# A change to a kernel

A Trainium2 kernel in raw Bass. Each change is traced through the code before it is run; then its result is given, and at the end why.

## The inputs

From the reference program:

~~~python
D_MODEL = 1024
BATCH = 1
SEQ = 512
DEPTH = 1
DEC_BATCH = 8
DEC_SEQ = 8
PAST_LEN = 4096
PAGE_SIZE = 128
MIX_WIDTH = D_MODEL
ML_WIDTH = MIX_WIDTH // 2
ML_HEADS = 4
ML_HD = ML_WIDTH // ML_HEADS
ML_CHUNK = 64
CONV_W = 4
RW_WIDTH = MIX_WIDTH - ML_WIDTH
RW_HD = 64
RW_HEADS = RW_WIDTH // RW_HD
DECAY_LORA = 64
AAA_LORA = 64
GATE_LORA = 128
PEER_HEADS = 8
N_KEYS = 128
N_EXPERTS = N_KEYS * N_KEYS
PEER_QDIM = 256
PEER_TOPK = 16
PEER_BLOCK = 128
NORM_EPS = 1e-6
ML_NORM_EPS = 1e-6
GN_EPS = RW_HD * 1e-5
M_INIT = -1e30
ML_COLS = 4 * ML_WIDTH + 2 * ML_HEADS
RW_COLS = 3 * RW_WIDTH + DECAY_LORA + AAA_LORA + GATE_LORA
IN_COLS = ML_COLS + RW_COLS
kernel_name = 'hymba_mlstm_rwkv7_peer_step'
~~~

The reference program's inputs, by name, type and shape:

~~~text
x_prompt: float32 [1, 512, 1024]
x_sample: float32 [8, 8, 1024]
state_mlstm_C: float32 [1, 8, 4, 128, 128]
state_mlstm_n: float32 [1, 8, 4, 128]
state_mlstm_m: float32 [1, 8, 4]
state_mlstm_conv: float32 [1, 8, 3, 1024]
state_rwkv_S: float32 [1, 8, 8, 64, 64]
state_rwkv_shift: float32 [1, 8, 1792]
norm_mix_g: float32 [1, 1024]
w_in: float32 [1, 1024, 3848]
ml_conv_w: float32 [1, 4, 1024]
ml_conv_b: float32 [1, 1024]
ml_b_i: float32 [1, 4]
ml_b_f: float32 [1, 4]
ml_norm_g: float32 [1, 512]
rw_mu: float32 [1, 1792]
rw_w0: float32 [1, 512]
rw_w2: float32 [1, 64, 512]
rw_a0: float32 [1, 512]
rw_a2: float32 [1, 64, 512]
rw_g2: float32 [1, 128, 512]
rw_k_k: float32 [1, 512]
rw_k_a: float32 [1, 512]
rw_r_k: float32 [1, 8, 64]
rw_gn_g: float32 [1, 512]
rw_gn_b: float32 [1, 512]
w_out: float32 [1, 1024, 1024]
norm_ffn_g: float32 [1, 1024]
peer_w_q: float32 [1, 1024, 2048]
peer_sub_keys: float32 [1, 8, 2, 128, 128]
peer_u: float32 [1, 16384, 1024]
peer_v: float32 [1, 16384, 1024]
norm_final_g: float32 [1024]
~~~

## The kernel

This version passes the check below. Parts that the changes do not touch are left out, as marked.

~~~python
import concourse.bass as bass
from concourse import mybir
from contextlib import ExitStack
import math
D = 1024
SEQ = 512
NB, NS = 8, 8
SAMP = NB * NS
NT = SEQ + SAMP
KD = D // 128
MLH = 4
NE = 128 * 128
PT = SEQ // 128
TILES = [(t * 128, 128) for t in range(PT)] + [(SEQ, SAMP)]
DS = SEQ - 64
FTILES = [(0, 128), (128, 128), (256, 128), (384, 64), (DS, 128)]
# ... lines 17 to 22 left out
HEADS, TOPK = 8, 16
GE = 4
EG = NE // 128 // GE
# ... lines 26 to 41 stand in the diff
HN = NT // 2
NEG = -1.0e30
ML_END = 2056
# ... lines 45 to 51 left out
def hybrid_step(nc, xT_d, x_d, par_d, small_d, conv0_d, shift0_d, cn0_d, s0_d, w_in, w2_d, a2_d, g2_d,
# ... lines 53 to 56 left out
    u32 = mybir.dt.uint32
# ... lines 58 to 60 left out
    AX = mybir.AxisListType
    ctx = ExitStack()
    with ctx:
        def sb(name, shape, dt=f32, scope=ctx):
            return scope.enter_context(nc.sbuf_tensor(name, shape, dt))
        def sem(name):
            return ctx.enter_context(nc.semaphore(name))
        bank = [ctx.enter_context(nc.psum_tensor(f"bank{i}", [128, 512], f32)) for i in range(8)]
# ... lines 69 to 72 left out
        mixT = sb("mixT", [128, KD, NT], scope=mix_sc)
        mix_sc.close()
        xlo = sb("xlo", [128, KD, NT], f32r)
# ... lines 76 to 150 left out
        X = {n: sb("rw_" + n, [128, NT], scope=rwk) for n in
# ... lines 152 to 171 left out
        PHS = [sb(f"PHS{i}", [128, 8, 64], scope=rwk) for i in range(2)]
# ... lines 173 to 178 left out
        gate = sb("gate", [128, 5, HEADS * TOPK], scope=pe_sc)
# ... lines 180 to 186 left out
        u_raw = sb("u_raw", [128, 2, KD, GU * 128], scope=pe_sc)
        u_lo = sb("u_lo", [128, 2, KD, GU * 128], f32r, scope=pe_sc)
# ... lines 189 to 193 left out
        xfT = mixT
        first = ExitStack()
# ... lines 196 to 198 left out
        u_hi = sb("u_hi", [128, 2, KD, GU * 128], f32r, scope=first)
        xhi = sb("xhi", [128, KD, DS], f32r, scope=first)
        sb("gap0", [128, KD * 64], scope=first)
        sub_sc = ExitStack()
        subT = sb("subT", [128, 16, 128], scope=sub_sc)
        sub_sc.close()
        actb = sb("actb", [128, 2, GU, DS], scope=first)
        sb("gap1", [128, 2 * GU * 64], scope=first)
        early = ExitStack()
        qT = sb("qT", [128, 16, NT], scope=early)
# ... lines 209 to 211 left out
        sqs = sb("sqs", [128, D], scope=norms)
# ... lines 213 to 215 left out
        gst = sb("gst", [128, 2, 128, GC], scope=first)
        hot_b = sb("hot_b", [128, 8, 128, 2], bf16, scope=first)
        hot_a = sb("hot_a", [128, 2, 2, 3, 128, 2], bf16, scope=first)
        hot_e = sb("hot_e", [128, 4, 128, 2], bf16, scope=first)
        lanes = sb("lanes", [128, 128, 2], bf16, scope=first)
        hk_ab = sb("hk_ab", [128, 2, 128], bf16, scope=first)
        hk_g = sb("hk_g", [128, 64, 3, 2], bf16, scope=first)
# ... lines 223 to 235 stand in the diff
        ci = sb("ci", [128, HEADS, 16], u32, scope=first)
        cab = sb("cab", [128, 2, HEADS * 16], u32, scope=first)
        cabf = sb("cabf", [128, 2, HEADS * 16], scope=first)
        cpos = sb("cpos", [128, 2, HEADS * 16], bf16, scope=first)
# ... lines 240 to 246 stand in the diff
        wts = sb("wts", [128, 2, GE, DS], scope=second)
        w_hi = sb("w_hi", [128, 2, GE, DS], f32r, scope=second)
        w_lo = sb("w_lo", [128, 2, GE, DS], f32r, scope=second)
        gring = sb("gring", [128, 2, NCH, GE, GC], scope=second)
        rows_v = sb("rows_v", [128, RING, D], scope=second)
# ... lines 252 to 254 left out
        x1_d = nc.dram_tensor("residual_scratch", [NT, D], f32, kind="Internal").ap()
        act_d = nc.dram_tensor("act_scratch", [EG, 128, GE * DS], f32, kind="Internal").ap()
        gate_d = nc.dram_tensor("gate_scratch", [NCH, 128, 128, GC], f32, kind="Internal").ap()
# ... lines 258 to 262 left out
        s_ring = [sem("ring_loaded0"), sem("ring_loaded1")]
        s_x1 = sem("x_loaded")
        s_sub = sem("subkeys_loaded")
        s_v = [sem("v_loaded0"), sem("v_loaded1")]
        s_act = [sem("act_stored0"), sem("act_stored1")]
        s_gst = [sem("gates_stored0"), sem("gates_stored1")]
        s_x1s = sem("residual_stored")
        s_u = [sem("u_loaded0"), sem("u_loaded1")]
        s_grp = [sem("group_loaded0"), sem("group_loaded1")]
        s_row = [sem(f"row_gathered{r}") for r in range(RING)]
# ... lines 273 to 277 left out
        def S(name):
            if name not in held:
                held[name] = sem(name)
            return held[name]
# ... lines 282 to 417 left out
        def _(pool):
            k = [0]
            def link(ins):
                k[0] += 1
                ins.then_inc(c_pool, 1)
                pool.wait_ge(c_pool, k[0])
# ... lines 424 to 486 left out
            link(pool.memset(rst_r[:, 0:SEQ:RCH], 0.0))
            pool.memset(rst_r[:, SEQ:NT:NS], 0.0).then_inc(s_const, 1)
            pool.wait_ge(S("mix_ready"), 8)
# ... lines 490 to 521 stand in the diff
        @block.scalar
        def _(act):
            k = [0]
            def link(ins):
                k[0] += 1
                ins.then_inc(c_act, 1)
                act.wait_ge(c_act, k[0])
            raised = {}
            def own(signal):
                raised[signal.name] = raised.get(signal.name, 0) + 1
                act.wait_ge(signal, raised[signal.name])
# ... lines 533 to 545 left out
            def copy_job(ji):
# ... lines 547 to 549 left out
                if kind == "v":
                    n = TILES[d][1]
                    act.activation(vaug[0:n, d, :, 0:128], bank[b][0:n, :].rearrange("p (h e) -> p h e", h=MLH),
                                   ACT.Copy).then_inc(s_pe, 1)
                elif kind == "g":
                    for dst, r, bias in ((gi, 0, small[:, 0:1]), (gf, 32, small[:, 1:2])):
                        act.activation(dst[:, 0:SEQ], bank[b][r:r + 4, :], ACT.Identity, bias=bias)
                        last = act.activation(dst[:, SEQ:NT], bank[b + 1][r:r + 4, 0:SAMP], ACT.Identity, bias=bias)
                    last.then_inc(s_pe, 1)
# ... lines 559 to 561 left out
                else:
                    ext, lead = (ext_q, 3) if kind == "q" else (ext_r, 1)
                    act.activation(ext[:, d, lead:lead + SEQ], bank[b][:, :], ACT.Copy)
                    act.activation(ext[:, d, lead + SEQ:].rearrange("p (b s) -> p b s", b=NB)[:, :, lead:],
                                   bank[b + 1][:, 0:SAMP].rearrange("p (b s) -> p b s", b=NB), ACT.Copy).then_inc(s_pe, 1)
# ... lines 567 to 578 left out
            def kk_root(p):
                act.wait_ge(S("kk_clamped"), p + 1)
                act.activation(X["t"][:, :], X["t"][:, :], ACT.Sqrt).then_inc(S("kk_norm"), 1)
# ... lines 582 to 603 left out
            for h in range(MLH):
# ... lines 605 to 621 left out
                for c in range(PT):
                    last = act.activation(wv[:, c, :], vaug[:, c, h, :], ACT.Copy, scale=mcol[:, c, 1, h:h + 1])
# ... lines 624 to 647 left out
                for t, (t0, n) in enumerate(TILES):
                    o = 129 * (t % 3)
                    last = act.activation(hs_t[0:n, t, :], bank[2 + t // 3][0:n, o:o + 128], ACT.Identity,
# ... lines 651 to 686 left out
            for p in range(4):
                step, rest = beside(p, prep, post)
                y = XP[p % 2]["y"]
                for tiles in GROUPS:
# ... lines 691 to 701 left out
                    for d in range(nd):
                        c_nv += 1
                        act.wait_ge(S("nv_done"), c_nv)
                        act.activation(NV[d][0:n, 0:ns, :], bank[d][0:n, 128:128 + 64 * ns].rearrange("p (s d) -> p s d", s=ns),
                                       ACT.Copy).then_inc(S("nv_ready"), 1)
                        own(S("nv_ready"))
                    step()
                    for s in range(nst - 1):
                        for d in range(nd):
                            act.wait_ge(S("stage_done"), (c_stg := c_stg + 1))
                            act.activation(XM[d][s % 2][0:n, 0:ns, 0:2, :],
                                           bank[d][0:n, 0:192 * ns].rearrange("p (s a d) -> p s a d", s=ns, a=3)[:, :, 0:2, :],
                                           ACT.Copy).then_inc(S("powers_ready"), 1)
# ... lines 715 to 718 left out
                    if n == 128:
                        for m in range(2):
                            for d in range(nd):
                                c_mg += 1
                                act.wait_ge(S("merge_a"), c_mg)
                                act.activation(TB[d][:, :, :, :].rearrange("p s a d -> p (s a d)"), bank[d][:, 0:256],
                                               ACT.Copy).then_inc(S("merge_b"), 1)
                                own(S("merge_b"))
                            step()
                    for d in range(nd):
                        c_ts += 1
                        act.wait_ge(S("ts_done"), c_ts)
                        act.activation(TS[d][0:n, 0:ns, :, :].rearrange("p s a d -> p (s a d)"), bank[d][0:n, 0:128 * ns],
                                       ACT.Copy).then_inc(S("ts_ready"), 1)
# ... lines 733 to 753 left out
            for t, (t0, n) in enumerate(FTILES):
                act.wait_ge(S("x1_ready"), 6 + t)
                link(act.activation(sqs[0:n, :], x1[0:n, t, :], ACT.Square, accum_out=st[0:n, t, 0:1]))
                act.activation(st[0:n, t, 1:2], st[0:n, t, 0:1], ACT.Sqrt, bias=eps_t[0:n, 0:1], scale=1.0 / D
                               ).then_inc(S("frms_ready"), 1)
                own(S("frms_ready"))
            for t, (t0, n) in enumerate(FTILES):
                act.wait_ge(S("xfT_done"), t + 1)
                for half in range(2):
                    ins = act.activation(xfT[:, 4 * half:4 * half + 4, t0:t0 + n],
# ... lines 764 to 848 stand in the diff
                q = g % 2
                act.wait_ge(s_v[q], i * 16 + 16 * (g // 2 + 1))
                act.wait_ge(S("sum_done"), i * 16 + 8 * (g + 1))
                act.activation(v_hi[:, q, :], v_raw[:, q, :], ACT.Copy).then_inc(S("v_hi_ready"), 1)
                act.wait_ge(S("weights_ready"), i * 2 + (g + 1))
                act.activation(w_hi[:, q, :, :], wts[:, q, :, :], ACT.Copy).then_inc(S("w_hi_ready"), 1)
            with act.Fori(0, EG // 2) as i:
                for q in range(2):
                    split_v(i, q)
            for t, (t0, n) in enumerate(FTILES):
# ... lines 859 to 864 left out
        def _(pe):
# ... lines 866 to 1267 left out
            for t, (t0, n) in enumerate(FTILES):
# ... lines 1269 to 1271 left out
                for kt in range(KD):
                    ins = pe.transpose(bank[4 + 2 * (t % 2) + kt // 4][:, n * (kt % 4):n * (kt % 4) + n],
                                       xf_rows(t)[0:n, 128 * kt:128 * kt + 128], ident[0:n, 0:n])
# ... lines 1275 to 1280 stand in the diff
                if j >= 2:
                    pe.wait_ge(S("qT_ready"), j - 1)
                b = 2 * (j % 2)
                for kt in range(KD):
                    lhsT = wring[:, pp % 2, kt, 128 * (j % 4):128 * (j % 4) + 128]
# ... lines 1286 to 1302 stand in the diff
                    pe.wait_ge(S(f"u_lo_ready{q}"), i * (step // 2) + (g // 2 + 1))
                pe.wait_ge(S("dot_banks_free"), i * (GU * step) + (GU * g + e + 1))
                es = slice(128 * e, 128 * e + 128)
                for kt in range(KD):
                    hi, lo = u_hi[:, q, kt, es], u_lo[:, q, kt, es]
                    xh, xl = xhi[:, kt, :], xlo[:, kt, :]
                    for m, (lhsT, rhs) in enumerate(((hi, xh), (hi, xl), (lo, xh))):
                        on = dict(start=kt == 0 and m == 0, stop=kt == KD - 1 and m == 2)
                        ins = mm(bank[b][:, 0:DS], lhsT, rhs[:, 0:DS], **on)
                ins.then_inc(S("dots_done"), 1)
            def gate_quad(i, t, k):
                pe.wait_ge(S("hots_ready"), i * 16 + (32 * t + k + 1))
                pe.wait_ge(S("gmat_copied"), i * 16 + (32 * t + k + 1))
                for j in range(4):
                    for part in range(3):
                        ins = mm(bank[5 + k % 2][:, 128 * j:128 * j + 128], hot_b[:, 2 * (k % 4) + j // 2, :, j % 2],
                                 hot_a[:, k % 2, j // 2, part, :, j % 2], start=part == 0, stop=part == 2)
# ... lines 1320 to 1330 stand in the diff
                n = FTILES[t][1]
# ... lines 1332 to 1348 stand in the diff
            pe.wait_ge(S("sum_banks_free"), 8)
            def sums(i, g, first=False, last=False):
                q = g % 2
                pe.wait_ge(S("w_lo_ready"), i * 2 + (g + 1))
                pe.wait_ge(S("v_lo_ready"), i * 2 + (g + 1))
                for c in range(KD):
                    for e in range(GE):
                        vs = slice(D * e + 128 * c, D * e + 128 * c + 128)
                        hi, lo = v_hi[:, q, vs], v_lo[:, q, vs]
                        for m, (lhsT, rhs) in enumerate(((hi, w_hi), (hi, w_lo), (lo, w_hi))):
                            on = dict(start=first and e == 0 and m == 0, stop=last and e == GE - 1 and m == 2,
# ... lines 1360 to 1376 left out
        def _(dve):
            k = [0]
            def link(ins):
                k[0] += 1
                ins.then_inc(c_dve, 1)
                dve.wait_ge(c_dve, k[0])
            raised = {}
            def own(signal):
                raised[signal.name] = raised.get(signal.name, 0) + 1
                dve.wait_ge(signal, raised[signal.name])
            TT, TS_, STT = dve.tensor_tensor, dve.tensor_scalar, dve.scalar_tensor_tensor
# ... lines 1388 to 1423 left out
            for lo, hi, w in ((0, SEQ, MCH), (SEQ, NT, NS)):
                v = [r[n][:, lo:hi].rearrange("p (c w) -> p c w", w=w) for n in ("W", "Ks", "E1")]
                last = TT(v[0], v[1], v[2][:, :, w - 1:w].to_broadcast([4, (hi - lo) // w, w]), ALU.add)
# ... lines 1427 to 1437 left out
            for h in range(MLH):
                last = TS_(wcolX[:, h, :], seqm[:, :], mcol[0:SAMP, PT, 1, h:h + 1], None, ALU.mult)
            last.then_inc(S("mcol_ready"), 1)
            own(S("mcol_ready"))
            def conv(h):
                for i, ct in enumerate((h, 4 + h)):
                    for part in range(2):
                        for j in range(CW):
# ... lines 1446 to 1452 left out
                            else:
                                last = STT(out=dst, in0=src, scalar=w, in1=dst, op0=ALU.mult, op1=ALU.add)
# ... lines 1455 to 1463 left out
            def shifted(dst, ct):
                for part in range(2):
# ... lines 1466 to 1473 left out
                    last = STT(out=o, in0=d, scalar=pcol("mu", ct), in1=cur, op0=ALU.mult, op1=ALU.add)
# ... lines 1475 to 1477 left out
            def kk_clamp(p, b):
                dve.wait_ge(S("kk_summed"), p + 1)
                for dst, src in zip(main_samp(X["t"]), (bank[b][:, :], bank[b + 1][:, 0:SAMP])):
                    last = TS_(dst, src, 1e-24, None, ALU.max)
# ... lines 1482 to 1490 left out
            def prep(p):
# ... lines 1492 to 1543 left out
                for dst, src, v in zip(main_samp(mixT[:, 4 + p, :]), (bank[4][:, :], bank[5][:, 0:SAMP]), main_samp(P["v"])):
                    last = TT(dst, src, v, ALU.mult)
# ... lines 1546 to 1558 left out
            for h in range(MLH):
# ... lines 1560 to 1583 left out
                for j in range(1, PT + NB):
# ... lines 1585 to 1588 left out
                    else:
                        last = STT(out=cnS[:, j - PT, :], in0=cn0[:, j - PT, h, :], scalar=dec[:, j:j + 1], in1=src,
# ... lines 1591 to 1608 left out
                for t, (t0, n) in enumerate(TILES):
                    o = 129 * (t % 3)
                    last = dve.bn_stats(st6[0:n, t, :], bank[2 + t // 3][0:n, o:o + 128])
# ... lines 1612 to 1632 left out
                for out, src in zip(main_samp(mixT[:, h, :]), (bank[6][:, :], bank[7][:, 0:SAMP])):
                    last = STT(out=out, in0=src, scalar=pcol("ml_g", h), in1=out, op0=ALU.mult, op1=ALU.mult)
# ... lines 1635 to 1687 left out
            for p in range(4):
# ... lines 1689 to 1691 left out
                for tiles in GROUPS:
# ... lines 1693 to 1742 left out
                    if n == 128:
                        for m in range(2):
                            for d in range(nd):
# ... lines 1746 to 1751 left out
                                TT(XM[d][(nst + m) % 2][:, :, 2, :], bank[d][:, 0:128].rearrange("p (s j) -> p s j", s=2),
                                   XM[d][(nst - 1 + m) % 2][:, :, 2, :], ALU.add).then_inc(S("merged"), 1)
# ... lines 1754 to 1756 left out
                    for tp in range(ns):
# ... lines 1758 to 1760 left out
                        if n == 128:
# ... lines 1762 to 1765 left out
                            for c in range(2):
# ... lines 1767 to 1769 left out
                                last = TT(pv_[:, :, c, :], src[:, :, 3, :], ev[:, :, c].unsqueeze(2).to_broadcast([128, 2, 64]),
                                          ALU.mult)
                        else:
# ... lines 1773 to 1775 left out
                            last = TT(PHS[q][:, :, :], bank[3][:, :].rearrange("p (c d) -> p c d", c=NB),
                                      EpE[:, p, 8:16].unsqueeze(2).to_broadcast([128, NB, 64]), ALU.mult)
                        last.then_inc(S("gh_copied"), 1)
# ... lines 1779 to 1786 left out
            for half in range(2):
                for t, (t0, n) in enumerate(FTILES):
# ... lines 1789 to 1791 left out
                    TT(x1[0:n, t, cs], bank[jj % 6][0:n, :], x1[0:n, t, cs], ALU.add).then_inc(S("x1_ready"), 1)
                    own(S("x1_ready"))
            dve.wait_ge(s_sub, 32)
# ... lines 1795 to 1804 left out
            def top16(val, ind, src, tmp):
                link(dve.max(val[:, 0:8], src))
                link(dve.max_index(ind[:, 0:8], val[:, 0:8], src))
                link(dve.match_replace(tmp, val[:, 0:8], src, -3.0e38))
                link(dve.max(val[:, 8:16], tmp))
                link(dve.max_index(ind[:, 8:16], val[:, 8:16], tmp))
            def split_u(g):
                dve.wait_ge(S("u_hi_ready"), g + 1)
                TT(u_lo[:, g % 2, :, :], u_raw[:, g % 2, :, :], u_hi[:, g % 2, :, :].bitcast(f32), ALU.subtract
                   ).then_inc(S(f"u_lo_ready{g % 2}"), 1)
            def sample_dot(s):
# ... lines 1816 to 1821 stand in the diff
                if pos == 1:
                    link(dve.tensor_copy(lanes[:, :, :], io128[:, :].unsqueeze(2).to_broadcast([128, 128, 2])))
# ... lines 1824 to 1827 left out
                link(TT(r, g, g0, ALU.subtract))
                link(dve.tensor_copy(g1, r))
                link(TT(g2_, r, g1, ALU.subtract))
                for k in range(n // 4):
                    quad = t0 // 4 + k
                    s = 2 * (quad % 4)
                    if k % 2 == 0:
                        both = [hk_ab[:, a, 4 * k:4 * k + 8].rearrange("p (r j) -> p r j", j=2).unsqueeze(2)
                                .to_broadcast([128, 4, 128, 2]) for a in range(2)]
                        every = lanes[:, :, :].unsqueeze(1).to_broadcast([128, 4, 128, 2])
                        if quad >= 4:
                            dve.wait_ge(S("gmat_done"), quad - 2)
                        TT(hot_b[:, s:s + 4, :, :], every, both[1], ALU.is_equal)
                        if quad:
                            dve.wait_ge(S("hots_ready"), quad)
                        link(TT(hot_e[:, :, :, :], every, both[0], ALU.is_equal))
                    if quad >= 2:
                        dve.wait_ge(S("gmat_done"), quad - 1)
                    rows_e = hot_e[:, 2 * (k % 2):2 * (k % 2) + 2, :, :]
# ... lines 1847 to 1882 stand in the diff
                link(dve.tensor_copy(cabf[0:n, :, :], cab[0:n, :, :]))
                a_, b_ = cabf[0:n, 0, :], cabf[0:n, 1, :]
                link(STT(out=a_, in0=b_, scalar=-12.0, in1=a_, op0=ALU.add, op1=ALU.max))
                dve.tensor_copy(cpos[0:n, 0, :], a_)
                link(TS_(b_, a_, 4.0, 48.0, ALU.mult, ALU.add))
# ... lines 1888 to 1915 stand in the diff
            dve.sem_inc(S("sum_banks_free"), 8)
            dve.wait_ge(S("sample_acts"), 1)
            link(TT(sdot[:, :], sdot[:, :], gate[:, 4, :], ALU.mult))
            def sample_add(s):
                dve.wait_ge(s_row[s % RING], 16 * ((SLOTS + s) // RING + 1))
                if s:
                    dve.wait_ge(S("row_added"), s)
                    STT(out=accS[:, :], in0=rows_v[:, s % RING, :], scalar=sdot[:, s:s + 1], in1=accS[:, :], op0=ALU.mult,
                        op1=ALU.add).then_inc(S("row_added"), 1)
# ... lines 1925 to 1933 left out
            def split_weights(g):
                q = g % 2
                dve.wait_ge(S("w_hi_ready"), g + 1)
                TT(w_lo[:, q, :, :], wts[:, q, :, :], w_hi[:, q, :, :].bitcast(f32), ALU.subtract).then_inc(S("w_lo_ready"), 1)
            def split_v(g):
                q = g % 2
                dve.wait_ge(S("v_hi_ready"), g + 1)
                TT(v_lo[:, q, :], v_raw[:, q, :], v_hi[:, q, :].bitcast(f32), ALU.subtract).then_inc(S("v_lo_ready"), 1)
# ... lines 1942 to 1952 left out
            for c in range(KD):
                dve.wait_ge(S("sum_done"), 2 * KD + 8 * (EG - 1) + c + 1)
                dve.tensor_copy(acc[:, c, 0:DS], bank[c][:, 0:DS]).then_inc(S("sum_banks_free"), 1)
            dve.wait_ge(s_x1, 16 * 11)
            for t, (t0, n) in enumerate(FTILES):
                if t < 4:
                    dve.wait_ge(S("back_done"), t + 1)
                else:
                    dve.wait_ge(S("row_added"), SLOTS)
                for half in range(2):
                    cs = slice(512 * half, 512 * half + 512)
                    more = bank[2 * t + half][0:n, :] if t < 4 else accS[:, cs]
                    last = TT(x1_late[0:n, t, cs], more, x1_late[0:n, t, cs], ALU.add)
                last.then_inc(S("x2_ready"), 1)
# ... lines 1967 to 1979 left out
    I = {k: np.asarray(v) for k, v in inputs.items()}
# ... lines 1981 to 1993 left out
    ins = [("xT", x.T), ("x", x), ("par", par), ("small", small), ("conv0", conv0), ("shift0", shift0), ("cn0", cn0),
           ("s0", s0), ("w_in", I["w_in"][0]), ("w2", I["rw_w2"][0]), ("a2", I["rw_a2"][0]), ("g2", I["rw_g2"][0]),
           ("w_out", I["w_out"][0]), ("gffn", I["norm_ffn_g"][0]), ("gfin", I["norm_final_g"]),
           ("w_q", I["peer_w_q"][0]), ("sub", sub), ("pu", pu), ("pu_rows", I["peer_u"][0]), ("pv", I["peer_v"][0])]
# ... lines 1998 to 2020 left out
~~~

## The check

Each version is built for the chip and then run in the instruction-level simulator with its race detector on. The run must end, and the outputs must be finite and agree with the reference within bounds. A version can fail by a data race, a semaphore race, a deadlock, NaN or inf, wrong values, a read of memory that it has not written, or a refusal by the build. The simulator fills memory that was never written with NaN and refuses most reads of bytes that still belong to an earlier tile.

## Change 1, to the kernel above

~~~diff
--- before.py
+++ after.py
@@ -26,16 +26,15 @@
 GU = 2
 UG = NE // 128 // GU
 ORDER = [4, 0, 1, 2, 3]
-PLAIN = [6, 6, 8, 8, 8]
-GATED = [0, 8, 8, 8, 4]
-DOTS = [0, 0, 15, 15, 14]
-FEED = [0, 2, 4, 6, 8, 11, 15, 15, 15]
-DOT0 = [sum(DOTS[:t]) + 3 * sum(GATED[:t]) for t in range(5)]
-PLAIN0 = [sum(PLAIN[:t]) + sum(GATED[:t]) for t in range(5)]
-GATED0 = [PLAIN0[t] + PLAIN[t] for t in range(5)]
-assert PLAIN0[4] + PLAIN[4] + GATED[4] == UG
+HEAD0 = 12
+GROUPS_OF = [0, 16, 16, 16, 4]
+G0 = [HEAD0 + sum(GROUPS_OF[:t]) for t in range(5)]
+assert G0[4] + GROUPS_OF[4] == UG
+HEAD_DOTS = 8
+DOTS = [3 if j in (8, 14, 15) else 2 for j in range(16)]
+DOT0 = [HEAD_DOTS + sum(DOTS) * t for t in range(4)]
+assert DOT0[3] + 15 == HEADS * TOPK
 SLOTS = HEADS * TOPK
-assert DOT0[4] + DOTS[4] + 3 * GATED[4] == SLOTS
 RING = 4
 GC = 32
 NCH = DS // GC
@@ -223,13 +222,13 @@
         hk_r = sb("hk_r", [128, 64, 2], scope=first)
         io128 = sb("io128", [128, 128], scope=first)
         hot_sc = ExitStack()
-        hot16 = sb("hot16", [128, 5, 4096], bf16, scope=hot_sc)
+        hot16 = sb("hot16", [128, 4096], bf16, scope=hot_sc)
         hot_sc.close()
-        sca = sb("sca", [128, 5, 2048], scope=first)
+        sca = sb("sca", [128, 3, 2048], scope=first)
         x1 = sca[:, :, :].rearrange("p t n -> p (t n)")[:, 0:5 * D].rearrange("p (t d) -> p t d", t=5)
         sc2 = sb("sc2", [128, 256], scope=first)
-        sv = sb("sv", [128, 16, 16], scope=first)
-        si = sb("si", [128, 16, 16], u32, scope=first)
+        sv = sb("sv", [128, 5, 16, 16], scope=first)
+        si = sb("si", [128, 5, 16, 16], u32, scope=first)
         sif = sb("sif", [128, 2, HEADS, 16, 2], bf16, scope=first)
         lane16 = sb("lane16", [128, 16, 2], bf16, scope=first)
         cv = sb("cv", [128, HEADS, 16], scope=first)
@@ -240,7 +239,7 @@
         isel = sb("isel", [128, 2, HEADS * 16], scope=first)
         mx8 = sb("mx8", [128, 2, HEADS], scope=first)
         first.close()
-        rows_u = [sca[:, ORDER[r // 2], D * (r % 2):D * (r % 2) + D] for r in range(RING)]
+        rows_u = [sca[:, 1 + r // 2, D * (r % 2):D * (r % 2) + D] for r in range(RING)]
         second = ExitStack()
         v_hi = sb("v_hi", [128, 2, GE * D], f32r, scope=second)
         v_lo = sb("v_lo", [128, 2, GE * D], f32r, scope=second)
@@ -490,32 +489,14 @@
             pool.iota(io128[:, :], pattern=[[1, 128]], base=0, channel_multiplier=0,
                       allow_small_or_imprecise_dtypes=True).then_inc(S("iota_ready"), 1)
             pool.wait_ge(S("iota_ready"), 1)
-            def split_u(g):
-                pool.wait_ge(S("u_hi_ready"), g + 1)
-                pool.tensor_tensor(u_lo[:, g % 2, :, :], u_raw[:, g % 2, :, :], u_hi[:, g % 2, :, :].bitcast(f32),
-                                   ALU.subtract).then_inc(S(f"u_lo_ready{g % 2}"), 1)
             def gather(s, dst, rows, used):
                 if s >= RING:
                     pool.wait_ge(S(used), s - RING + 1)
                 pool.indirect_dma_start(dst, None, rows[:, :], bass.IndirectOffsetOnAxis(pick[:, s:s + 1], 0)
                                         ).then_inc(s_row[s % RING], 16)
-            def row_u(s):
-                if s < SLOTS:
-                    gather(s, rows_u[s % RING], pu_rows, "row_used")
-            split_u(0)
-            for pos in range(5):
-                for j, g in enumerate(range(PLAIN0[pos], GATED0[pos])):
-                    split_u(g + 1)
-                    for r in range(FEED[j], FEED[j + 1]):
-                        if r < DOTS[pos]:
-                            row_u(DOT0[pos] + 2 + r)
-                if pos == 1:
-                    pool.wait_ge(S("picked"), 1)
-                    pool.wait_ge(S("routed"), 2)
-                    for s in range(2):
-                        row_u(s)
-                for s in range(DOT0[pos] + DOTS[pos] + 2, DOT0[pos] + DOTS[pos] + 2 + 3 * GATED[pos]):
-                    row_u(s)
+            pool.wait_ge(S("picked"), 1)
+            for s in range(SLOTS):
+                gather(s, rows_u[s % RING], pu_rows, "row_used")
             pool.wait_ge(S("sum_banks_free"), 4)
             for s in range(SLOTS):
                 gather(s, rows_v[:, s % RING, :], pv, "row_added")
@@ -764,85 +745,72 @@
                                          bank[4 + 2 * (t % 2) + half][:, 0:4 * n].rearrange("p (k n) -> p k n", k=4), ACT.Copy)
                 ins.then_inc(S("xfT_ready"), 1)
                 own(S("xfT_ready"))
+            act.activation(xhi[:, :, :], xfT[:, :, 0:DS], ACT.Copy).then_inc(S("xhi_ready"), 1)
             for j in range(16):
                 act.wait_ge(S("qproj_done"), j + 1)
                 b = 2 * (j % 2)
                 act.activation(qT[:, j, 0:HN], bank[b][:, 0:HN], ACT.Copy)
                 act.activation(qT[:, j, HN:NT], bank[b + 1][:, 0:HN], ACT.Copy).then_inc(S("qT_ready"), 1)
-            act.wait_ge(s_x1s, 16 * 5)
-            for pos, t in enumerate(ORDER):
-                n = FTILES[t][1]
-                act.wait_ge(S("scores_done"), pos + 1)
-                for b in range(4):
-                    ins = act.activation(sca[0:n, t, 512 * b:512 * b + 512], bank[4 + b][0:n, :], ACT.Copy)
-                ins.then_inc(S("scores_ready"), 1)
-                own(S("scores_ready"))
-            act.activation(xhi[:, :, :], xfT[:, :, 0:DS], ACT.Copy).then_inc(S("xhi_ready"), 1)
             act.sem_inc(S("dot_banks_free"), 2)
             act.sem_inc(S("gmat_copied"), 2)
             for q in range(2):
                 act.sem_inc(s_act[q], 16)
                 act.sem_inc(s_gst[q], 16)
-            def split_u(i, step, g):
-                act.wait_ge(s_u[g % 2], i * (8 * step) + 16 * (g // 2 + 1))
-                act.wait_ge(S("dots_done"), i * (GU * step) + GU * (g + 1))
+            def split_u(g):
+                act.wait_ge(s_u[g % 2], 16 * (g // 2 + 1))
+                act.wait_ge(S("dots_done"), GU * (g + 1))
                 act.activation(u_hi[:, g % 2, :, :], u_raw[:, g % 2, :, :], ACT.Copy).then_inc(S("u_hi_ready"), 1)
-            def gelu_tile(i, step, g, e):
+            def gelu_tile(g, e):
                 q, b = g % 2, 2 * (e % 2)
                 if e == 0:
-                    act.wait_ge(s_act[q], i * (8 * step) + 16 * (g // 2 + 1))
-                act.wait_ge(S("dots_done"), i * (GU * step) + (2 * GU + GU * g + e + 1))
+                    act.wait_ge(s_act[q], 16 * (g // 2 + 1))
+                act.wait_ge(S("dots_done"), 2 * GU + GU * g + e + 1)
                 act.activation(actb[:, q, e, :], bank[b][:, 0:DS], ACT.Gelu).then_inc(S("dot_banks_free"), 1)
-            def store_acts(i, step, g):
-                act.wait_ge(S("dot_banks_free"), i * (GU * step) + (GU * (g + 1) + 2))
-                row = act_d[i * (step // 2) + g // 2] if isinstance(i, int) else act_d[bass.ds(i * (step // 2) + g // 2, 1)].squeeze(0)
+            def store_acts(g):
+                act.wait_ge(S("dot_banks_free"), GU * (g + 1) + 2)
                 q = g % 2
-                act.dma_start(row[:, GU * DS * q:GU * DS * (q + 1)], actb[:, q, :, :].rearrange("p e n -> p (e n)")
+                act.dma_start(act_d[g // 2][:, GU * DS * q:GU * DS * (q + 1)], actb[:, q, :, :].rearrange("p e n -> p (e n)")
                               ).then_inc(s_act[q], 16)
             def shift_exp(pos, t):
                 n = FTILES[t][1]
                 act.wait_ge(S("shifted"), pos + 1)
                 act.activation(gate[0:n, t, :], gate[0:n, t, :], ACT.Exp).then_inc(S("gexp_ready"), 1)
-            def copy_quad(i, t, k):
+            def copy_quad(quad):
+                k, c = quad % 16, quad // 8
                 o = 4 * (k % 8)
                 if k % 8 == 0:
-                    act.wait_ge(s_gst[k // 8], i * 16 + 16 * (2 * t + 1))
-                act.wait_ge(S("gmat_done"), i * 16 + (32 * t + k + 1))
-                act.activation(gst[:, k // 8, :, o:o + 4].rearrange("p a t -> p t a"),
+                    act.wait_ge(s_gst[c % 2], 16 * (c // 2 + 1))
+                act.wait_ge(S("gmat_done"), quad + 1)
+                act.activation(gst[:, c % 2, :, o:o + 4].rearrange("p a t -> p t a"),
                                bank[5 + k % 2][:, :].rearrange("p (t a) -> p t a", t=4), ACT.Copy
                                ).then_inc(S("gmat_copied"), 1)
                 if k % 8 == 7:
-                    act.wait_ge(S("gmat_copied"), i * 16 + (2 + 32 * t + k + 1))
-                    c = 4 * t + k // 8
-                    chunk = gate_d[2 * i + c] if isinstance(i, int) else gate_d[bass.ds(i * 2 + c, 1)].squeeze(0)
-                    act.dma_start(chunk, gst[:, k // 8, :, :]).then_inc(s_gst[k // 8], 16)
-            act.wait_ge(S("scores_done"), 5)
-            act.sem_inc(S("dots_seen"), 1)
-            split_u(0, 0, 0)
-            for pos, t in enumerate(ORDER):
-                with act.Fori(0, PLAIN[pos] // 2) as i:
-                    for q in range(2):
-                        g = PLAIN0[pos] + q
-                        split_u(i, 2, g + 1)
-                        for e in range(GU):
-                            gelu_tile(i, 2, g, e)
-                        store_acts(i, 2, g)
-                shift_exp(pos, t)
-                def gated(i, last=False):
-                    for j in range(4):
-                        g = GATED0[pos] + j
-                        if not (last and j == 3):
-                            split_u(i, 4, g + 1)
-                        for e in range(GU):
-                            gelu_tile(i, 4, g, e)
-                            for k in range(2):
-                                copy_quad(i, t, 4 * j + 2 * e + k)
-                        store_acts(i, 4, g)
-                if 0 < pos < 4:
-                    with act.Fori(0, GATED[pos] // 4) as i:
-                        gated(i)
-                elif pos:
-                    gated(0, last=True)
+                    act.wait_ge(S("gmat_copied"), 2 + quad + 1)
+                    act.dma_start(gate_d[c], gst[:, c % 2, :, :]).then_inc(s_gst[c % 2], 16)
+            split_u(0)
+            for g in range(HEAD0):
+                split_u(g + 1)
+                for e in range(GU):
+                    gelu_tile(g, e)
+                store_acts(g)
+                if g == 4:
+                    shift_exp(0, ORDER[0])
+                if g == 8:
+                    shift_exp(1, ORDER[1])
+            for g in range(HEAD0, UG):
+                if g + 1 < UG:
+                    split_u(g + 1)
+                for e in range(GU):
+                    gelu_tile(g, e)
+                    if g < G0[4]:
+                        copy_quad(2 * (g - HEAD0) + e)
+                    else:
+                        for r in range(2):
+                            copy_quad(96 + 4 * (g - G0[4]) + 2 * e + r)
+                store_acts(g)
+                if g - 8 in G0[1:4]:
+                    pos = G0[1:4].index(g - 8) + 2
+                    shift_exp(pos, ORDER[pos])
             act.wait_ge(S("row_used"), SLOTS)
             act.activation(sdot[:, :], sdot[:, :], ACT.Gelu).then_inc(S("sample_acts"), 1)
             def split_v(i, g):
@@ -1275,6 +1243,16 @@
                 ins.then_inc(S("xfT_done"), 1)
             pe.wait_ge(S("xfT_ready"), 5)
             pe.wait_ge(S("x1_ready"), 10)
+            def scores(j):
+                pe.wait_ge(S("qT_ready"), j + 1)
+                if j == 0:
+                    pe.wait_ge(s_sub, 32)
+                if j >= 2:
+                    pe.wait_ge(S("scores_read"), j - 1)
+                for t, (t0, n) in enumerate(FTILES):
+                    ins = mm(bank[4 + 2 * (j % 2) + t // 4][0:n, 128 * (t % 4):128 * (t % 4) + 128], qT[:, j, t0:t0 + n],
+                             subT[:, j, :], start=True, stop=True)
+                ins.then_inc(S("scores_done"), 1)
             for j in range(16):
                 pp = j // 4
                 pe.wait_ge(s_ring[pp % 2], 16 * (pp // 2 + 2))
@@ -1286,17 +1264,9 @@
                     mm(bank[b][:, 0:HN], lhsT, xfT[:, kt, 0:HN], start=kt == 0, stop=kt == KD - 1)
                     ins = mm(bank[b + 1][:, 0:HN], lhsT, xfT[:, kt, HN:NT], start=kt == 0, stop=kt == KD - 1)
                 ins.then_inc(S("qproj_done"), 1)
-            pe.wait_ge(S("qT_ready"), 16)
-            pe.wait_ge(s_sub, 32)
-            for pos, t in enumerate(ORDER):
-                t0, n = FTILES[t]
-                if pos:
-                    pe.wait_ge(S("scores_ready"), pos)
-                for j in range(16):
-                    ins = mm(bank[4 + j // 4][0:n, 128 * (j % 4):128 * (j % 4) + 128], qT[:, j, t0:t0 + n], subT[:, j, :],
-                             start=True, stop=True)
-                ins.then_inc(S("scores_done"), 1)
-            pe.wait_ge(S("scores_ready"), 5)
+                if j:
+                    scores(j - 1)
+            scores(15)
             def dots(i, step, g, e):
                 q, b = g % 2, 2 * (e % 2)
                 if e == 0:
@@ -1320,11 +1290,11 @@
                 ins.then_inc(S("gmat_done"), 1)
             pe.sem_inc(S("dots_done"), 2 * GU)
             pe.wait_ge(S("xlo_ready"), 1)
+            with pe.Fori(0, HEAD0 // 2) as i:
+                for q in range(2):
+                    for e in range(GU):
+                        dots(i, 2, q, e)
             for pos, t in enumerate(ORDER):
-                with pe.Fori(0, PLAIN[pos] // 2) as i:
-                    for q in range(2):
-                        for e in range(GU):
-                            dots(i, 2, PLAIN0[pos] + q, e)
                 if pos == 0:
                     continue
                 pe.wait_ge(S("routed"), pos + 1)
@@ -1332,17 +1302,18 @@
                 for a, src in enumerate((isel[0:n, 0, :], isel[0:n, 1, :], gate[0:n, t, :])):
                     ins = pe.transpose(bank[4][:, 128 * a:128 * a + n], src, ident[0:n, 0:n])
                 ins.then_inc(S("hk_done"), 1)
-                def gated(i):
+                if pos < 4:
+                    with pe.Fori(0, GROUPS_OF[pos] // 8) as i:
+                        for j in range(8):
+                            for e in range(GU):
+                                dots(i, 8, G0[pos] + j, e)
+                                gate_quad(i, t, 2 * j + e)
+                else:
                     for j in range(4):
                         for e in range(GU):
-                            dots(i, 4, GATED0[pos] + j, e)
-                            for k in range(2):
-                                gate_quad(i, t, 4 * j + 2 * e + k)
-                if pos < 4:
-                    with pe.Fori(0, GATED[pos] // 4) as i:
-                        gated(i)
-                else:
-                    gated(0)
+                            dots(0, 8, G0[pos] + j, e)
+                            for r in range(2):
+                                gate_quad(0, t, 4 * j + 2 * e + r)
             pe.sem_inc(S("sum_done"), 2 * KD)
             pe.wait_ge(S("dot_banks_free"), GU * UG + 2)
             pe.wait_ge(S("gmat_copied"), DS // 4 + 2)
@@ -1816,6 +1787,27 @@
                 dve.wait_ge(s_row[s % RING], 16 * (s // RING + 1))
                 dve.tensor_tensor_reduce(rows_u[s % RING], rows_u[s % RING], xs[:, :], 1.0, 0.0, ALU.mult, ALU.add,
                                          sdot[:, s:s + 1]).then_inc(S("row_used"), 1)
+            def between(pos, j):
+                split_u(G0[pos] + j + 1)
+                for r in range(sum(DOTS[:j]), sum(DOTS[:j + 1])):
+                    sample_dot(DOT0[pos - 1] + r)
+                after = ORDER[pos + 1]
+                if j == 0:
+                    candidates(after)
+                if j < 8:
+                    best_pairs(after, j)
+                if j == 7:
+                    shift_gates(pos + 1, after)
+                if j == 9:
+                    positions(after)
+                if j == 10:
+                    find_places(after)
+                if j == 11:
+                    place_keys(after)
+                if j == 12:
+                    sum_keys(after)
+                if j == 13:
+                    norm_gates(pos + 1, after)
             def one_hots(pos, t):
                 t0, n = FTILES[t]
                 dve.wait_ge(S("hk_done"), pos)
@@ -1847,36 +1839,39 @@
                     TT(hot_a[:, quad % 2, :, :, :, :], rows_e.unsqueeze(2).to_broadcast([128, 2, 3, 128, 2]),
                        hk_g[:, 2 * k:2 * k + 2, :, :].unsqueeze(3).to_broadcast([128, 2, 3, 128, 2]), ALU.mult
                        ).then_inc(S("hots_ready"), 1)
-                    if k % 4 == 1 and GATED0[pos] + k // 4 + 1 < UG:
-                        split_u(GATED0[pos] + k // 4 + 1)
-                    if k % 4 < 3:
-                        sample_dot(DOT0[pos] + DOTS[pos] + 3 * (k // 4) + k % 4)
+                    if pos < 4 and k % 2:
+                        between(pos, k // 2)
+                    if pos == 4:
+                        if k % 4 == 1 and G0[4] + k // 4 + 1 < UG:
+                            split_u(G0[4] + k // 4 + 1)
+                        if k < 15:
+                            sample_dot(DOT0[3] + k)
                 dve.wait_ge(S("hots_ready"), (t0 + n) // 4)
-            def route_tile(pos, t):
+            cand = sca[:, 0, 0:112 * HEADS].rearrange("p (h c) -> p h c", h=HEADS)
+            hot = hot16[:, :]
+            def candidates(t):
                 n = FTILES[t][1]
-                sc = sca[:, t, :]
-                dve.wait_ge(S("scores_ready"), pos + 1)
-                for j in range(16):
-                    top16(sv[0:n, j, :], si[0:n, j, :], sc[0:n, 128 * j:128 * j + 128], sc2[0:n, 0:128])
-                    if j % 2 and j // 2 < DOTS[pos]:
-                        sample_dot(DOT0[pos] + j // 2)
-                link(dve.tensor_copy(sif[0:n, :, :, :, :], si[0:n, :, :].rearrange("p (h a) j -> p a h j", a=2).unsqueeze(4)
+                link(dve.tensor_copy(sif[0:n, :, :, :, :], si[0:n, t, :, :].rearrange("p (h a) j -> p a h j", a=2).unsqueeze(4)
                                      .to_broadcast([n, 2, HEADS, 16, 2])))
-                cand = sc[0:n, 0:112 * HEADS].rearrange("p (h c) -> p h c", h=HEADS)
-                first_v, second_v = [sv[0:n, a:16:2, :] for a in range(2)]
-                TT(cand[:, :, 0:64].rearrange("p h (a b) -> p h a b", a=4),
+                first_v, second_v = [sv[0:n, t, a:16:2, :] for a in range(2)]
+                TT(cand[0:n, :, 0:64].rearrange("p h (a b) -> p h a b", a=4),
                    first_v[:, :, 0:4].unsqueeze(3).to_broadcast([n, HEADS, 4, 16]),
                    second_v.unsqueeze(2).to_broadcast([n, HEADS, 4, 16]), ALU.add)
-                link(TT(cand[:, :, 64:112].rearrange("p h (a b) -> p h a b", a=12),
+                link(TT(cand[0:n, :, 64:112].rearrange("p h (a b) -> p h a b", a=12),
                         first_v[:, :, 4:16].unsqueeze(3).to_broadcast([n, HEADS, 12, 4]),
                         second_v[:, :, 0:4].unsqueeze(2).to_broadcast([n, HEADS, 12, 4]), ALU.add))
-                for h in range(HEADS):
-                    top16(cv[0:n, h, :], ci[0:n, h, :], cand[:, h, :], sc2[0:n, 0:112])
-                    if 8 + h < DOTS[pos]:
-                        sample_dot(DOT0[pos] + 8 + h)
-                gt = gate[0:n, t, :].rearrange("p (h k) -> p h k", h=HEADS)
+            def best_pairs(t, h):
+                n = FTILES[t][1]
+                top16(cv[0:n, h, :], ci[0:n, h, :], cand[0:n, h, :], sc2[0:n, 0:112])
+            def gate_heads(t):
+                n = FTILES[t][1]
+                return n, gate[0:n, t, :].rearrange("p (h k) -> p h k", h=HEADS)
+            def shift_gates(pos, t):
+                n, gt = gate_heads(t)
                 TT(gt, cv[0:n, :, :], cv[0:n, :, 0:1].to_broadcast([n, HEADS, 16]), ALU.subtract).then_inc(S("shifted"), 1)
                 own(S("shifted"))
+            def positions(t):
+                n = FTILES[t][1]
                 cif = ci[0:n, :, :].rearrange("p h k -> p (h k)")
                 TS_(cab[0:n, 0, :], cif, 4, None, ALU.logical_shift_right)
                 link(TS_(cab[0:n, 1, :], cif, 2, None, ALU.logical_shift_right))
@@ -1888,28 +1883,89 @@
                 link(STT(out=b_, in0=a_, scalar=16.0, in1=b_, op0=ALU.mult, op1=ALU.min))
                 link(dve.tensor_copy(a_, cif))
                 link(TT(cpos[0:n, 1, :], a_, b_, ALU.subtract))
-                hot = hot16[0:n, t, :]
-                link(TT(hot.rearrange("p (k j r) -> p k j r", k=128, j=16),
+            def find_places(t):
+                n = FTILES[t][1]
+                link(TT(hot[0:n, :].rearrange("p (k j r) -> p k j r", k=128, j=16),
                         cpos[0:n, :, :].rearrange("p a (k r) -> p (a k) r", r=2).unsqueeze(2).to_broadcast([n, 128, 16, 2]),
                         lane16[0:n, :, :].unsqueeze(1).to_broadcast([n, 128, 16, 2]), ALU.is_equal))
-                hot5 = hot.rearrange("p (a h k j) -> p a h k j", a=2, h=HEADS, k=8)
+            def place_keys(t):
+                n = FTILES[t][1]
+                hot5 = hot[0:n, :].rearrange("p (a h k j) -> p a h k j", a=2, h=HEADS, k=8)
                 link(TT(hot5, hot5, sif[0:n, :, :, :, :].rearrange("p a h j r -> p a h (j r)").unsqueeze(3)
                         .to_broadcast([n, 2, HEADS, 8, 32]), ALU.mult))
+            def sum_keys(t):
+                n = FTILES[t][1]
                 link(dve.tensor_reduce(isel[0:n, :, :].rearrange("p a (k r) -> p (a k) r", r=2),
-                                       hot.rearrange("p (k j r) -> p k r j", k=128, j=16), AX.X, ALU.add))
+                                       hot[0:n, :].rearrange("p (k j r) -> p k r j", k=128, j=16), AX.X, ALU.add))
+            def norm_gates(pos, t):
+                n, gt = gate_heads(t)
                 dve.wait_ge(S("gexp_ready"), pos + 1)
                 link(dve.tensor_reduce(mx8[0:n, 0, :], gt, AX.X, ALU.add))
                 link(dve.reciprocal(mx8[0:n, 1, :], mx8[0:n, 0, :]))
                 TT(gt, gt, mx8[0:n, 1, :].unsqueeze(2).to_broadcast([n, HEADS, 16]), ALU.mult).then_inc(S("routed"), 1)
                 own(S("routed"))
+            def key_list(j, t):
+                n = FTILES[t][1]
+                top16(sv[0:n, t, j, :], si[0:n, t, j, :],
+                      bank[4 + 2 * (j % 2) + t // 4][0:n, 128 * (t % 4):128 * (t % 4) + 128], sc2[0:n, 0:128])
+            for j in range(14):
+                dve.wait_ge(S("scores_done"), j + 1)
+                for t in range(5):
+                    key_list(j, t)
+                dve.sem_inc(S("scores_read"), 1)
+            dve.wait_ge(S("qproj_done"), 16)
             dve.wait_ge(S("xhi_ready"), 1)
             TT(xlo[:, :, 0:DS], xfT[:, :, 0:DS], xhi[:, :, :].bitcast(f32), ALU.subtract).then_inc(S("xlo_ready"), 1)
-            route_tile(0, 4)
+            split_u(0)
+            for j in (14, 15):
+                dve.wait_ge(S("scores_done"), j + 1)
+                for t in range(2):
+                    key_list(j, t)
+                split_u(j - 13)
+                for t in range(2, 5):
+                    key_list(j, t)
+            dve.wait_ge(s_x1s, 16 * 5)
+            split_u(3)
+            candidates(4)
+            for h in range(5):
+                best_pairs(4, h)
+            split_u(4)
+            for h in range(5, 8):
+                best_pairs(4, h)
+            shift_gates(0, 4)
+            positions(4)
+            split_u(5)
+            find_places(4)
+            place_keys(4)
+            split_u(6)
+            sum_keys(4)
+            norm_gates(0, 4)
             link(STT(out=isel[:, 0, :], in0=isel[:, 0, :], scalar=128.0, in1=isel[:, 1, :], op0=ALU.mult, op1=ALU.add))
             dve.tensor_copy(pick[:, :], isel[:, 0, :]).then_inc(S("picked"), 1)
             own(S("picked"))
+            candidates(0)
+            for h in range(2):
+                best_pairs(0, h)
+            split_u(7)
+            for h in range(2, 7):
+                best_pairs(0, h)
+            split_u(8)
+            best_pairs(0, 7)
+            shift_gates(1, 0)
+            positions(0)
+            find_places(0)
+            split_u(9)
+            place_keys(0)
+            split_u(10)
+            sum_keys(0)
+            norm_gates(1, 0)
+            for s in range(4):
+                sample_dot(s)
+            split_u(11)
+            for s in range(4, HEAD_DOTS):
+                sample_dot(s)
+            split_u(12)
             for pos in range(1, 5):
-                route_tile(pos, ORDER[pos])
                 one_hots(pos, ORDER[pos])
             dve.wait_ge(S("dots_done"), 2 * GU + GU * UG)
             dve.wait_ge(S("row_used"), SLOTS)
~~~

### Trace

1. Hunks in order.
 - Constants: GATED/PLAIN/FEED become HEAD0, GROUPS_OF, G0, DOTS, DOT0.
 - SBUF: hot16 to one tile, sca to 3 tiles, sv/si to 5 tiles; rows_u on sca[1], sca[2].
 - Pool: split_u and the interleaved row gathers go; a plain gather loop after `picked`.
 - ACT: early xhi; score copies, `s_x1s` wait, `scores_done` wait and `dots_seen` increment go; group loop unrolled.
 - PE: scores per j into banks 4-7, new `scores_read`; head of 12 groups, then 8-group bodies.
 - DVE: between(), routing split into pieces, key_list read from PSUM, all split_u.

2. Constants. G0 = [12,12,28,44,60], and 60+4 = 64 = UG. sum(DOTS) = 13·2+3·3 = 35, so DOT0 = [8,43,78,113] and 113+15 = 128. Slots 0-7 run in the head, 8-112 in pos 1-3, 113-127 in pos 4 (`k < 15`). Each slot comes once, in order.

3. SBUF aliasing. hot16 is 8192 bytes per partition and closes before sca, so it is exactly sca[:,0,:]. sca is 24576 bytes; x1 takes the first 20480. rows_u uses sca[1] and sca[2], disjoint from hot16. Does cand (3584 bytes of sca[0]) collide with hot? find_places follows best_pairs h=7, whose top16 ends in link; the next candidates follows sum_keys, also linked. The order on DVE is therefore by completed waits. The region total falls by 16384+32768 in the two aliased buffers' terms; the actual end falls by 16384 (sca) and rises by 8192 (sv, si). No space question.

4. Is x1 overwritten before its store? ACT's `s_x1s` wait went, but DVE has `dve.wait_ge(s_x1s, 16 * 5)` before candidates(4), the first write into sca. The pool's first gather waits `picked`, raised after that. key_list writes only sv, si and sc2, which lie past sca. Closed.

5. PSUM for scores. qproj j uses banks 0-3; scores j uses 4,5 for even j and 6,7 for odd. scores(j) waits `scores_read` ≥ j-1: j=2 needs 1, raised after list j=0; j=15 needs 14, exactly what the 14-trip loop raises. The raise is `dve.sem_inc`, a sequencer step, but each top16 links every instruction, so the bank reads are complete. Transposes into 4-7 were copied by `xfT_ready` 5; x1 adds by `x1_ready` 10. Tiles 0-3 take columns 0, 128, 256, 384; tile 4 the next bank. start=True clears bits over the bank, but no score accumulates over a second matmul, so the Trainium skill's PSUM page makes this harmless. DVE reading max, max_index and match_replace from PSUM has one PSUM tensor, with SBUF output.

6. Dots after scores. Bank 0 and 2 get dots after scores(15), which waits `qT_ready` 16. Bank 4 (keys transpose) and 5, 6 (gates) wait for `routed` 2 and `hots_ready`, raised by DVE after all key lists.

7. xlo over xfT. mixT and xlo share an address and xfT is mixT. DVE waits `qproj_done` 16 and `xhi_ready` 1 before the in-place subtract, so both readers are finished. qproj 15 needs only `qT_ready` 14 and the ring; scores(13) before it needs `scores_read` 12. No cycle.

8. subT under actb. The `scores_done` wait on ACT is gone. gelu_tile(0,0) waits `dots_done` 4+1 = 5; the sequencer adds 4, so one real dot is required. That follows scores(15) on PE, and the Trainium skill's TensorE page says matmuls complete in program order. Closed. u_hi is written by split_u(0) once `dots_done` reaches 2, possibly while scores run, but scores read qT and subT only.

9. u pipeline. ACT split g waits 2(g+1): the initial 4 makes this groups through g-2. DVE split g waits `u_hi_ready` g+1 and inherits that for u_lo. PE head: i + 1 per parity. Body pos 1, i=1, j=7: g=19, wait 4+10 = 14, i.e. the 14th odd group, 27 = 12+15. Correct.

10. Head deadlock? DVE runs shift_gates(0) before split 5; ACT's shift_exp(0) follows group 4, before ACT split 6. DVE norm_gates(0) needs gelu 4, whose u_lo 4 was split earlier. For tile 0, shift_gates(1) precedes split 9; ACT does split 9, gelu 8, shift_exp(1), then split 10. norm_gates(1) follows. sample_dot 0-3 needs gathers freed by `picked`; slot 4 needs `row_used` 1. All advance.

11. Body. At relative k=2j+1 DVE splits G0+j+1; ACT does that split after copying quads 2j-2 and 2j-1, whose hots were written earlier. Hot quad 2j+1 needs `gmat_done` for quads up to 2j-1, group G0+j-1, already split. shift_gates(pos+1) at j=7; ACT shift_exp at g = 20, 36, 52 needs quads through 17, hots at k=17; norm_gates at j=13 comes later. At j=15 the next group's first split is made. pos 4: k=1,5,9 split 61, 62, 63; k=13 is excluded.

12. ACT copies. copy_quad: c = quad//8, 112/8 = 14 = NCH; bank 5+k%2 matches PE as 16 is even. s_gst wait 16(c//2+1) matches the initial 16. Gates: pos 4 quads 96+4j+2e+r, last 111.

13. isel reuse: sum_keys(after) at j=12 overwrites isel after DVE's `hk_done` wait, so the transposes are complete. pick from tile 4 is finished through own(`picked`) before sum_keys(0). sif and cv are rewritten only after place_keys and own(`shifted`).

14. Is the removed `act.sem_inc(S("dots_seen"), 1)` needed? No printed line waits on it; the sync block is left out, so this cannot be settled and does not carry the verdict. The moved sv, si and lane16 are first written by DVE in this phase; hidden overlays are likewise not shown.

15. No fault found in the printed lines. The riskiest new access is cand and hot16 over x1, closed by the DVE `s_x1s` wait; next is actb over subT, closed by `dots_done` 5. The forecast is a pass, with a residual doubt over `dots_seen`.

Verdict before the run: it passes the check (chance of passing: 77 in 100).

### Result

The version passed the check. It also gave the right result on a Trainium2 chip.

## Why change 1 passed

A near version failed with a data race:

~~~text
RaceCondition: Single-core race (core 0)
WRITE(xlo) without proper synchronization with prior op READ(mixT) which is PE instruction #3044, but this WRITE is only synchronized with PE instructions through #3043.
Prior Instruction I-7066 :  PE Matmult wait:S[ring_loaded0]>=32 out=[dt.float32@bank0_set:[[512, 128], [1, 288]]] in=[dt.float32@mixT_set:[[4608, 128], [1, 288]], dt.float32@wring_set:[[8192, 128], [1, 128]]] start_tensor_calc=True stop_tensor_calc=False tile_size=(128, 128) tile_position=(0, 0) 
[cut]
~~~

From that version to this one (the hunks that bear on the fault; 7 others are left out):

~~~diff
--- before.py
+++ after.py
@@ -1895,29 +1905,38 @@
                 TT(gt, gt, mx8[0:n, 1, :].unsqueeze(2).to_broadcast([n, HEADS, 16]), ALU.mult).then_inc(S("routed"), 1)
                 own(S("routed"))
+            def key_list(j, t):
+                n = FTILES[t][1]
+                top16(sv[0:n, t, j, :], si[0:n, t, j, :],
+                      bank[4 + 2 * (j % 2) + t // 4][0:n, 128 * (t % 4):128 * (t % 4) + 128], sc2[0:n, 0:128])
+            for j in range(14):
+                dve.wait_ge(S("scores_done"), j + 1)
+                for t in range(5):
+                    key_list(j, t)
+                dve.sem_inc(S("scores_read"), 1)
+            dve.wait_ge(S("qproj_done"), 16)
             dve.wait_ge(S("xhi_ready"), 1)
             TT(xlo[:, :, 0:DS], xfT[:, :, 0:DS], xhi[:, :, :].bitcast(f32), ALU.subtract).then_inc(S("xlo_ready"), 1)
-            for j in range(16):
-                if j == 15:
-                    dve.wait_ge(S("qproj_done"), 16)
-                    split_u(0)
+            split_u(0)
+            for j in (14, 15):
                 dve.wait_ge(S("scores_done"), j + 1)
-                for t, (t0, n) in enumerate(FTILES):
-                    top16(sv[0:n, t, j, :], si[0:n, t, j, :],
-                          bank[4 + 2 * (j % 2) + t // 4][0:n, 128 * (t % 4):128 * (t % 4) + 128], sc2[0:n, 0:128])
-                dve.sem_inc(S("scores_read"), 1)
+                for t in range(2):
+                    key_list(j, t)
+                split_u(j - 13)
+                for t in range(2, 5):
+                    key_list(j, t)
             dve.wait_ge(s_x1s, 16 * 5)
-            split_u(1)
+            split_u(3)
             candidates(4)
-            for h in range(4):
+            for h in range(5):
                 best_pairs(4, h)
-            split_u(2)
-            for h in range(4, 8):
+            split_u(4)
+            for h in range(5, 8):
                 best_pairs(4, h)
             shift_gates(0, 4)
-            split_u(3)
             positions(4)
+            split_u(5)
             find_places(4)
-            split_u(4)
             place_keys(4)
+            split_u(6)
             sum_keys(4)
             norm_gates(0, 4)
~~~

The easiest place to break is the in-place subtract `TT(xlo[:, :, 0:DS], xfT[:, :, 0:DS], ...)`. `mixT` is allocated, `mix_sc.close()` frees it, and `xlo` has the same size, so `xlo` takes its bytes; `xfT = mixT`. All 16 query projections read `xfT` on PE.

Before the change, `xhi` was copied on ACT after the score copies. PE started scores only after `qT_ready` 16, so `xhi_ready` implied that every projection was done. Change 1 copies `xhi` right after the `xfT` copies, before ACT's first wait on `qproj_done`, so `xhi_ready` no longer orders DVE behind those reads. `dve.wait_ge(S("qproj_done"), 16)`, placed before the subtract, does.

The near version put that wait inside `if j == 15`, after the subtract, which waited only for `xhi_ready`. Its message names WRITE(xlo) against READ(mixT) by matmul I-7066: out bank0, width 288 = `HN`, `ring_loaded0>=32` = 16·(0//2+2). That is a projection, likely the first one at `j` = 0. DVE was ordered only through #3043, likely the last PE instruction before it.

The wait cannot hang: `qproj` 15 follows `scores(13)`, which needs `scores_read` 12, and the 14-trip loop raises 14.

The overlap comes from the code, the missing order from the message. The chip's right result is a separate run.

The trace in hindsight. The forecast was right. Step 7 decided it: it found that `xlo` and `mixT` share an address and named `qproj_done` 16 with `xhi_ready` as the two orders needed; the near version lacked the first of them before the subtract. Step 15 ranked `cand` and `hot16` over `x1` as the riskiest, while the near version failed at step 7's place. Step 14 rested on the left-out sync block; the pass shows that dropping `dots_seen` stopped nothing. Recounts that hold: `DOT0` = [8, 43, 78, 113]; wait 4+10 = 14 for group 27; 112/8 = 14 = `NCH`; last quad 111.

To carry over. When a producer copy such as `xhi` is moved earlier, check which other readers its semaphore had ordered; an in-place write over an aliased buffer then needs its own wait for those readers, placed before the write.
